# A change to a kernel

A Trainium2 kernel in Tile. Each change is traced through the code before it is run; then its result is given, and at the end why.

## The inputs

From the reference program:

~~~python
D_MODEL = 1024
BATCH = 1
SEQ = 256
DEPTH = 2
CHUNK = 64
HEAD_DIM = 128
MIX_WIDTH = D_MODEL
RET_WIDTH = MIX_WIDTH // 2
SB_WIDTH = MIX_WIDTH - RET_WIDTH
N_RET_HEADS = RET_WIDTH // HEAD_DIM
N_SB_HEADS = SB_WIDTH // HEAD_DIM
D_FF = ((8 * D_MODEL // 3 + 255) // 256) * 256
SB_BLOCK = 128
ROPE_BASE = 10000.0
EPS = 1e-6
IN_WIDTHS = (RET_WIDTH, RET_WIDTH, RET_WIDTH, RET_WIDTH, SB_WIDTH, SB_WIDTH, SB_WIDTH)
IN_WIDTH = sum(IN_WIDTHS)
IN_SPLITS = tuple(int(c) for c in np.cumsum(IN_WIDTHS)[:-1])
HEAD_DIM_2 = 64
ROPE_THETA = 10000.0
NEG_INF = -1e30
Q_BLOCK = 128
MLA_HEADS = 8
MLA_Q_RANK = 256
MLA_KV_RANK = 128
MLA_NOPE_DIM = 64
MLA_ROPE_DIM = 32
MLA_V_DIM = 64
DIL_PATTERNS = ((128, 1), (512, 4), (2048, 16))
DIL_HEADS_PER_GROUP = 4
DIL_HEADS = DIL_HEADS_PER_GROUP * len(DIL_PATTERNS)
BAND_BLOCK = 128
NA_HEADS = 8
NA_KH = 8
NA_KW = 16
GRID_W = 64
N_BRANCH = 3
D_FF_2 = -(-(8 * D_MODEL) // (3 * 256)) * 256
B_COLS = 3 * DIL_HEADS * HEAD_DIM_2
def setup_inputs(seed=0):
    out = dict(first_inputs(seed))
    for name, value in second_inputs(seed + 1).items():
        if name != "x":
            out[name + "_2"] = value
    return out
def setup_inputs(seed=0):
    import zlib
    import numpy as np
    out = dict(_drawn_inputs(seed))
    spreads = {}
    factors = {'ret_norm_g': 4.667,
     'sb_norm_g': 2.686,
     'g_mix_2': 8.0,
     'g_q_2': 8.0,
     'g_kv_2': 8.0,
     'rpb_2': 3.756,
     'g_ffn_2': 5.224,
     'g_final_2': 5.465}
    for name, (base, spread) in spreads.items():
        noise = np.random.default_rng([zlib.crc32(name.encode()), seed]).standard_normal(out[name].shape)
        drawn = base * np.exp(spread * noise) if base else spread * noise
        out[name] = __import__('jax').numpy.asarray(drawn.astype(out[name].dtype))
    for name, factor in factors.items():
        out[name] = (out[name] * factor).astype(out[name].dtype)
    return out
~~~

## The kernel

This version passes the check below. Parts that the changes do not touch are left out, as marked.

~~~python
import math
from contextlib import ExitStack
import numpy as np
import concourse.bacc as bacc
import concourse.bass as bass
import concourse.tile as tile
from concourse import mybir
from concourse.bass_utils import run_bass_kernel_spmd
F32 = mybir.dt.float32
F32R = mybir.dt.float32r
BF16 = mybir.dt.bfloat16
AF = mybir.ActivationFunctionType
# ... lines 13 to 15 left out
S = 256
D = 1024
DEPTH = 2
FF = 2816
NKT = D // 128
NFT = FF // 128
EPS = 1e-6
NEG = -1e30
CW = 1024
TOK = np.array([(p // 64) + 4 * (p % 64) for p in range(S)])
def lay_tm(w, n=512):
    k, c = w.shape
    kt = k // 128
    g = min(CW // n, kt)
    out = []
    if g == kt and CW // (n * g) > 1:
        m = CW // (n * g)
# ... lines 33 to 36 left out
    for c0 in range(0, c, n):
        for k0 in range(0, kt, g):
            a = w[k0 * 128:(k0 + g) * 128, c0:c0 + n].reshape(-1, 128, n)
            out.append(np.ascontiguousarray(a.transpose(1, 0, 2)).reshape(128, -1))
    return out
def lay_fm(w):
    return lay_tm(w, 128)
def lay_all(d):
    ch = []
    for l in range(DEPTH):
        w = d["w_in"][l]
        rq, rk, rv, rg, sq, sk, sv = (w[:, 512 * i:512 * (i + 1)] for i in range(7))
        ch += lay_tm(sv) + lay_fm(sq) + lay_fm(sk) + lay_tm(rq) + lay_tm(rk) + lay_tm(rv) + lay_tm(rg)
# ... lines 50 to 52 left out
    for l in range(DEPTH):
# ... lines 54 to 56 left out
        ch += lay_tm(qkv_b[:, :512]) + lay_fm(cq) + lay_fm(ckv)
        ch += lay_fm(np.concatenate([np.zeros((D, 64), w.dtype), kr, kr[:, 16:], kr[:, :16]], 1))
# ... lines 59 to 63 left out
        ch += lay_tm(uq, 512)
        ukv = d["w_ukv_2"][l].reshape(128, 8, 128)
        ch.append(np.concatenate([ukv[:, :, :64].reshape(128, 512), ukv[:, :, 64:].reshape(128, 512)], 1))
        ga, gb, gc = (gates[:, D * i:D * (i + 1)] for i in range(3))
        ch += lay_fm(gb) + lay_fm(qkv_c[:, :512]) + lay_fm(qkv_c[:, 512:1024]) + lay_tm(qkv_c[:, 1024:])
        ch += lay_fm(d["w_pb_2"][l]) + lay_fm(ga) + lay_fm(d["w_pa_2"][l]) + lay_fm(gc) + lay_fm(d["w_pc_2"][l])
        ch += lay_fm(d["w_o_2"][l])
        ch += lay_ffn(d["w1_2"][l], d["w3_2"][l], d["w2_2"][l])
    sizes = [c.shape[1] for c in ch]
# ... lines 73 to 80 stand in the diff
    cs = np.clip(c - 8, 0, 48)
    dr = r[None, :] - r[:, None] + 7
    dc = c[None, :] - c[:, None] + 15
    inside = (c[None, :] >= cs[:, None]) & (c[None, :] < cs[:, None] + 16)
    a = rpb[:, :, dr, np.clip(dc, 0, 30)]
    a = np.where(inside[None, None], a, np.asarray(NEG, rpb.dtype))
    return np.ascontiguousarray(a.reshape(DEPTH, 8, 2, 128, S).transpose(0, 1, 3, 2, 4))
def lay_gains(d):
    rows, at = [], {}
    for name in ("norm1_g", "norm2_g", "ret_norm_g", "sb_norm_g", "final_g", "g_mix_2", "g_q_2", "g_kv_2", "g_ffn_2", "g_final_2"):
        g = d[name].reshape(-1, 128)
        at[name] = sum(len(r) for r in rows)
        rows.append(g)
    return np.ascontiguousarray(np.concatenate(rows).T), at
# ... lines 95 to 100 left out
def constants():
# ... lines 102 to 120 left out
    cos, sin = np.concatenate([c, c], 1).T, np.concatenate([-s, s], 1).T
# ... lines 122 to 131 left out
    for d in (com, b1, b2, b3):
        at, o = {}, 0
        for k, v in d.items():
            at[k] = (o, v.shape[1])
            o += v.shape[1]
        out.append((np.ascontiguousarray(np.concatenate([v.astype(np.float32) for v in d.values()], 1)), at))
    return out
class Pair:
    def __init__(self, hi, lo):
        self.hi, self.lo = hi, lo
    def __getitem__(self, at):
# ... lines 143 to 148 stand in the diff
        self.gat = at["gains"]
        pool = lambda n, b, **k: ctx.enter_context(tc.tile_pool(name=n, bufs=b, **k))
        self.const = pool("const", 1)
        self.wp = pool("wp", 1)
        self.act = pool("act", 1)
        self.sm = pool("sm", 3)
        self.ps = pool("ps", 1, space=PSUM)
        self.k = {}
        self.next_raw = self.next_split = self.next_use = 0
        self.off = np.concatenate([[0], np.cumsum(np.array(sizes) * 128)])
        self.raw, self.pair = {}, {}
        self.left = []
        self.rope_eng = self.nc.vector
    RAW, HI, LO = 4, 6, 6
    CUT = 512
    def fetch(self, upto):
        nc = self.nc
        while self.next_raw < min(upto, len(self.sizes)):
            i = self.next_raw
            n = self.sizes[i]
            t = self.wp.tile([128, CW], F32, tag="raw", bufs=self.RAW, name="raw")
# ... lines 170 to 173 left out
    def split(self, upto):
        nc = self.nc
        while self.next_split < min(upto, len(self.sizes)):
# ... lines 177 to 180 left out
            hi = self.wp.tile([128, CW], F32R, tag="hi", bufs=self.HI, name="hi")
            lo = self.wp.tile([128, CW], F32R, tag="lo", bufs=self.LO, name="lo")
            for c in range(0, n, self.CUT):
                c = slice(c, min(n, c + self.CUT))
                nc.scalar.copy(out=hi[:, c], in_=raw[:, c])
                nc.vector.tensor_tensor(out=lo[:, c], in0=raw[:, c], in1=hi[:, c].bitcast(F32), op=ALU.subtract)
            self.pair[i] = Pair(hi, lo)
            self.next_split += 1
    def chunk(self, inner, ahead=4):
        i = self.next_use
        self.split(i + 1 + ahead)
        self.fetch(i + 4 + ahead)
        self.next_use += 1
        n = self.sizes[i]
        return self.pair.pop(i)[:, :n].rearrange("p (k n) -> p k n", n=inner)
    def mm3(self, out, l, r, start, stop):
        mm = self.nc.tensor.matmul
        mm(out, l.hi, r.hi, start=start, stop=False, skip_group_check=True)
        mm(out, l.hi, r.lo, start=False, stop=False, skip_group_check=True)
# ... lines 200 to 210 stand in the diff
            for k in range(min(g, nk - k0)):
                for i in range(2):
                    self.mm3(out[i][:, :n], xT[:, k0 + k, 128 * i:128 * (i + 1)], c[:, k, :], k0 + k == 0, k0 + k == nk - 1)
            if then and k0 == self.STATS * g:
# ... lines 215 to 243 stand in the diff
            nc.scalar.copy(out=out.hi, in_=ps)
            nc.vector.tensor_tensor(out=out.lo, in0=ps, in1=out.hi.bitcast(F32), op=ALU.subtract)
        else:
            nc.scalar.mul(out=out.hi, in_=ps, mul=scale)
# ... lines 248 to 253 stand in the diff
    def rsqrt(self, out, ssq, n):
        nc = self.nc
        w = ssq.shape[-1]
        t = self.sm.tile([128, 8], F32, tag="rs", name="rs")
        nc.vector.tensor_scalar(out=t[:, :w], in0=ssq, scalar1=1.0 / n, scalar2=EPS, op0=ALU.mult, op1=ALU.add)
        nc.gpsimd.tensor_tensor(out=out, in0=t[:, :w], in1=self.mh[:, :w], op=ALU.pow)
    def load_const(self, name, pool):
        arr = self.a[name]
        t = pool.tile([128, arr.shape[1]], F32, tag=name, name=name)
        self.nc.sync.dma_start(out=t, in_=arr)
        for k, (o, n) in self.at[name].items():
            self.k[k] = t[:, o:o + n]
    def transposes(self, src, tag):
        b = self.bank(tag).rearrange("p (k t) -> p k t", k=4)
        for k in range(4):
            self.nc.tensor.transpose(b[:, k, :], src[:, 128 * k:128 * (k + 1)], self.k["ident"])
        return b
    URGENT = 400
# ... lines 272 to 280 stand in the diff
        if n["last"]:
            self.norm_squares(n, m)
            for j in (m, m + 1):
                self.nc.scalar.mul(out=n["y"][:, j, :], in_=self.x[:, j, :], mul=n["g"][:, j:j + 1])
            return
        self.norm_pair(n, m)
        self.norm_squares(n, m)
    def norm_pair(self, n, m):
        nc = self.nc
        for j in (m, m + 1):
            x, o = self.x[:, j, :], n["T"][:, j, :]
# ... lines 292 to 295 left out
            nc.scalar.mul(out=o.hi, in_=x, mul=g)
            nc.vector.scalar_tensor_tensor(out=o.lo, in0=x, scalar=g, in1=o.hi.bitcast(F32), op0=ALU.mult, op1=ALU.subtract)
    def norm_squares(self, n, m):
        nc = self.nc
        for i, acc in enumerate(n["acc"]):
            sq = self.act.tile([128, 2, S], F32, tag="sq", bufs=2, name="sq")
            if i:
                for j in (0, 1):
                    nc.scalar.activation(out=sq[:, j, :], in_=self.x[:, m + j, :], func=AF.Square, scale=n["inner"][:, m + j:m + j + 1])
            else:
                self.squares = nc.scalar.activation(out=sq, in_=self.x[:, m:m + 2, :], func=AF.Square).ins
            s0, s1 = sq[:, 0, :], sq[:, 1, :]
# ... lines 308 to 310 left out
            if m == 0:
                nc.gpsimd.tensor_tensor(out=acc, in0=s0, in1=s1, op=ALU.add)
            else:
                for t in (s0, s1):
                    nc.gpsimd.tensor_tensor(out=acc, in0=acc, in1=t, op=ALU.add)
    def norm_sums(self, n):
        b = self.bank("pt")
        for i, acc in enumerate(n["acc"]):
            for j in range(2):
                self.mm(b[:, 2 * i + j:2 * i + j + 1], acc[:, 128 * j:128 * (j + 1)], self.k["ones"][:, 0:1], start=(i + j == 0))
        for t in n.get("rest", ()):
            for j in range(2):
                self.mm(b[:, j:j + 1], t[:, 128 * j:128 * (j + 1)], self.k["ones"][:, 0:1], start=False)
        return b
    def norm_cols(self, n):
        nc = self.nc
        b = self.norm_sums(n)
        if n["inner"] is None:
            n["rs"] = self.sm.tile([128, 2], F32, tag="rr", name="rr")
            self.rsqrt(n["rs"], b[:, 0:2], D)
            return
        r = self.sm.tile([128, 8], F32, tag="rf", name="rf")
        self.rsqrt(r[:, 0:2], b[:, 0:2], D)
        nc.gpsimd.tensor_tensor(out=r[:, 2:4], in0=r[:, 0:2], in1=r[:, 0:2], op=ALU.mult)
        nc.vector.tensor_tensor(out=r[:, 2:4], in0=b[:, 2:4], in1=r[:, 2:4], op=ALU.mult)
        self.rsqrt(r[:, 4:6], r[:, 2:4], D)
        rs = self.sm.tile([128, 2], F32, tag="rr", name="rr")
        nc.gpsimd.tensor_tensor(out=rs, in0=r[:, 4:6], in1=r[:, 0:2], op=ALU.mult)
        n["rs"], n["r"] = rs, r
    def norm_end(self, n):
# ... lines 341 to 345 left out
        R = self.act.tile([128, S], F32, tag="R", name="R")
        nc.scalar.copy(out=R, in_=rows[:, 0, :])
        for m in range(NKT):
            nc.vector.scalar_tensor_tensor(out=self.x[:, m, :], in0=self.x[:, m, :], scalar=n["inner"][:, m:m + 1], in1=rows[:, 1, :], op0=ALU.mult, op1=ALU.mult)
        return rs, R
    def add(self, b, m, n, R=None):
        nc = self.nc
        with self.tc.high_priority(offset=self.URGENT):
# ... lines 354 to 375 stand in the diff
        b = self.half("pt")
        for n, (rs, o) in enumerate(cols):
            for i in range(2):
                dg = self.act.tile([128, 128], F32, tag="diag", bufs=2, name="diag")
                nc.vector.tensor_scalar(out=dg, in0=self.k["ident"], scalar1=rs[:, o + i:o + i + 1], scalar2=None, op0=ALU.mult)
                self.mm(b[:, n, 128 * i:128 * (i + 1)], self.k["ones"], dg, start=(n + i == 0))
        return b
    def row(self, rs):
        b = self.row_bcast([(rs, 0)])
        r = self.act.tile([128, S], F32, tag="R", name="R")
        self.nc.scalar.copy(out=r, in_=b[:, 0, :])
        return r
    def ffn(self, n, nxt):
# ... lines 389 to 424 stand in the diff
        hd = 512 // nh
        v = ps.rearrange("p (h x) -> p h x", h=nh)
        bc = lambda t: t[:, hd * i:hd * (i + 1)].unsqueeze(1).to_broadcast([128, nh, hd])
        a = pool.tile([128, 512], F32, tag="p", bufs=2, name="ra")
        b = pool.tile([128, 512], F32, tag="pT", bufs=2, name="rb")
        for t, tab in ((a, cc), (b, ss)):
            nc.vector.scalar_tensor_tensor(out=t.rearrange("p (h x) -> p h x", h=nh), in0=v, scalar=rs[:, i:i + 1], in1=bc(tab), op0=ALU.mult, op1=ALU.mult)
        av, bv = (t.rearrange("p (h e d) -> p h e d", h=nh, e=2) for t in (a, b))
        self.rope_eng.tensor_tensor(out=av, in0=av, in1=bv[:, :, ::-1, :], op=ALU.add)
        return a
    def mixer1(self, l, n, nxt):
        nc = self.nc
        with self.tc.tile_pool(name="mix1", bufs=1) as pool:
            k = self.k
            xT = n["T"]
            first = self.tm(xT, NKT, then=lambda: self.norm_cols(n))
            rn, R = self.norm_end(n)
            mixT = self.pair_tile(pool, [128, NKT, S], "mixT")
# ... lines 443 to 450 left out
            def value(name, banks=None):
                t = pool.tile([128, 2, 512], F32, tag=name, name=name)
                for i, b in enumerate(banks or self.tm(xT, NKT)):
                    nc.scalar.mul(out=t[:, i, :], in_=b, mul=rn[:, i:i + 1])
                return t
            sv = value("sv", first)
            if l:
              with self.tc.issue_after(self.squares):
                self.nc.scalar.preload_act_table_set("natural_log_exp_and_others")
            sT = []
            Rb = R.unsqueeze(1).to_broadcast([128, 2, S])
# ... lines 462 to 469 stand in the diff
                c = slice(128 * h, 128 * (h + 1))
                self.mm(ov[:, 2 * e, :], w[:, 0:128], v[:, 0, c], start=(e == 0))
                self.mm(ov[:, 2 * e + 1, :], w[:, 128:256], v[:, 0, c], start=False, stop=False)
                self.mm(ov[:, 2 * e + 1, :], w[:, 256:384], v[:, 1, c], start=False)
            def heads_T(o, kt, name):
                b = self.bank("pt").rearrange("p (k t) -> p k t", k=4)
                for j in range(4):
                    nc.tensor.transpose(b[:, j, :], o[:, j, :], k["ident"])
# ... lines 478 to 481 left out
            def stick(hp):
                ov = self.bank("ov").rearrange("p (a t) -> p a t", a=4)
                for e in range(2):
                    h = 2 * hp + e
                    z = self.bank("sc")
                    zz = z[:, :384]
                    self.mm(z[:, 0:256], sk[:, h, 0:128], sq[:, h, :], stop=False)
                    self.mm(z[:, 256:384], sk[:, h, 128:256], sq[:, h, 128:256], start=False, stop=False)
                    self.mm(z[:, 0:128], self.identb, self.smaskb, start=False, stop=False)
                    self.mm(z[:, 256:384], self.identb, self.smaskb, start=False, stop=False)
                    m = pool.tile([128, 384], F32, tag="m", bufs=2, name="m")
                    na = pool.tile([128, 384], F32, tag="na", bufs=2, name="na")
                    nc.vector.tensor_scalar(out=m, in0=zz, scalar1=0.0, scalar2=None, op0=ALU.max)
                    nc.vector.scalar_tensor_tensor(out=na, in0=m, scalar=-2.0, in1=zz, op0=ALU.mult, op1=ALU.add)
                    nc.scalar.activation(out=na, in_=na, func=AF.Exp)
                    nc.scalar.activation(out=na, in_=na, func=AF.Ln, bias=k["ones"][:, 0:1])
                    mp = self.pair_tile(pool, [128, 384], "mp", bufs=2)
                    nc.vector.tensor_tensor(out=m, in0=m, in1=na, op=ALU.add)
                    nc.scalar.copy(out=mp.hi, in_=m)
                    nc.vector.tensor_tensor(out=mp.lo, in0=m, in1=mp.hi.bitcast(F32), op=ALU.subtract)
                    for t in (mp.hi, mp.lo):
                        self.mm(zz, self.tnegr, t, start=False, stop=False)
                    self.mm(z[:, 128:256], k["nones"], m[:, 256:384], start=False, stop=True)
                    w = pool.tile([128, 384], F32, tag="w", bufs=2, name="w")
                    self.last_exp = nc.scalar.activation(out=w, in_=zz, func=AF.Exp).ins
                    pv(ov, e, w, sv, h)
                q = pool.tile([128, 512], F32, tag="osq", name="osq")
                nc.scalar.activation(out=q, in_=ov.rearrange("p a t -> p (a t)"), func=AF.Square)
# ... lines 510 to 513 left out
                o = pool.tile([128, 4, 128], F32, tag="o", bufs=2, name="o")
                nc.vector.tensor_tensor(out=o, in0=ov, in1=rs.unsqueeze(2).to_broadcast([128, 4, 128]), op=ALU.mult)
# ... lines 516 to 521 left out
            for nm in ("rq", "rk"):
                t = pool.tile([128, 4, S], F32, tag=nm, name=nm)
                for i, b in enumerate(self.tm(xT, NKT)):
                    a = self.rope_tm(b, i, k["cc1"], k["ss1"], 4, pool, rn)
                    bt = self.transposes(a, "pt")
                    nc.scalar.copy(out=t[:, :, 128 * i:128 * (i + 1)], in_=bt)
# ... lines 528 to 530 left out
            def retention(hp):
                ov = self.bank("ov").rearrange("p (a t) -> p a t", a=4)
                for e in range(2):
                    h = 2 * hp + e
                    z = self.bank("sc")
                    self.mm(z[:, 0:256], rk[:, h, 0:128], rq[:, h, :])
                    self.mm(z[:, 256:384], rk[:, h, 128:256], rq[:, h, 128:256], start=False)
                    w = pool.tile([128, 384], F32, tag="w", bufs=2, name="w")
                    nc.vector.tensor_tensor(out=w, in0=z[:, :384], in1=k["dec"][:, 384 * h:384 * (h + 1)], op=ALU.mult)
                    pv(ov, e, w, rv, h)
# ... lines 541 to 543 left out
                for j in range(4):
                    nc.vector.bn_stats(out=st[:, j, :], in_=ov[:, j, :])
# ... lines 546 to 548 left out
                o = pool.tile([128, 4, 128], F32, tag="o", bufs=2, name="o")
                for j in range(4):
                    nc.vector.tensor_scalar(out=o[:, j, :], in0=ov[:, j, :], scalar1=mv[:, j, 0:1], scalar2=rs[:, j:j + 1], op0=ALU.subtract, op1=ALU.mult)
                return o
            def retention_gate(hp, o):
                gv = gt[:, :, 256 * hp:256 * (hp + 1)].rearrange("p i (h d) -> p h i d", h=2)
                ow = o.rearrange("p (h i) d -> p h i d", h=2)
                nc.vector.tensor_tensor(out=ow, in0=ow, in1=gv, op=ALU.mult)
                heads_T(o, 2 * hp, "ret_norm_g")
            os = [retention(hp) for hp in range(2)]
            gt = pool.tile([128, 2, 512], F32, tag="gt", name="gt")
            for i, b in enumerate(self.tm(xT, NKT)):
                with self.tc.issue_after(self.last_exp):
# ... lines 562 to 568 stand in the diff
                for j, b in enumerate(banks):
                    c = self.columns(4)
                    for e in range(2):
                        for kt in range(4):
                            self.mm3(b[:, e, :], c[:, e, kt, :], mixT[:, part + kt, :], part == 4 and e + kt == 0, part == 0 and kt == 3)
                    if part == 0:
                        self.add(b, 2 * j, n2)
            return n2
    def mixer2(self, l, n, nxt):
        nc = self.nc
        k = self.k
        with self.tc.tile_pool(name="mix2", bufs=1) as pool:
            xT = n["T"]
            first = self.tm(xT, NKT, then=lambda: self.norm_cols(n))
            rs, R = self.norm_end(n)
            Rb = R.unsqueeze(1).to_broadcast([128, 2, S])
            rh = self.sm.tile([128, 4], F32, tag="rh", name="rh")
            nc.gpsimd.tensor_scalar(out=rh[:, 0:2], in0=rs, scalar1=0.5, scalar2=None, op0=ALU.mult)
            nc.gpsimd.tensor_tensor(out=rh[:, 2:4], in0=rs, in1=rs, op=ALU.mult)
# ... lines 588 to 590 left out
            def qk_b(n, banks=None):
                for i, b in enumerate(banks or self.tm(xT, NKT)):
                    a = self.rope_tm(b, i, k["cc2"], k["ss2"], 8, pool, rs)
                    bt = self.transposes(a, "pt")
                    c = slice(128 * i, 128 * (i + 1))
                    nq = max(0, min(4, 6 - 4 * n))
                    if nq:
                        nc.scalar.copy(out=qd[:, 4 * n:4 * n + nq, c], in_=bt[:, :nq, :])
                    if nq < 4:
                        p0 = 4 * n + nq - 6
                        u = kdv[:, p0:p0 + 4 - nq, :, c]
                        nc.scalar.copy(out=u[0:64, :, 0, :], in_=bt[0:64, nq:, :])
                        nc.vector.tensor_copy(out=u[64:128, :, 1, :], in_=bt[64:128, nq:, :])
            qk_b(0, first)
            cq = self.fm2(xT, "sc")
            ck = self.fm2(xT, "sc")
            early = pool.tile([128, 8, S], F32, tag="mg", name="early")
            lat, sq, kr = early[:, 0:3, :], early[:, 3:6, :], early[:, 6, :]
            nc.scalar.activation(out=sq[:, 0:2, :], in_=cq, func=AF.Square)
            nc.scalar.activation(out=sq[:, 2, :], in_=ck[:, 0, :], func=AF.Square)
            for j in range(3):
                nc.scalar.mul(out=lat[:, j, :], in_=cq[:, j, :] if j < 2 else ck[:, 0, :], mul=self.gains("g_q_2", l, 2)[:, j:j + 1] if j < 2 else self.gains("g_kv_2", l, 1))
            nc.vector.tensor_tensor(out=kr, in0=ck[:, 1, :], in1=k["tabk"], op=ALU.mult)
            nc.gpsimd.tensor_tensor(out=kr, in0=kr, in1=R, op=ALU.mult)
            qk_b(1)
            st = self.bank("pt")
            for j, i in ((0, 0), (0, 1), (1, 0), (1, 1)):
                kts = (0, 1) if j == 0 else (2,)
                for m in kts:
                    self.mm(st[:, 2 * j + i:2 * j + i + 1], sq[:, m, 128 * i:128 * (i + 1)], k["ones"][:, 0:1], start=(m == 0 and i == 0), stop=m == kts[-1])
            rl = self.sm.tile([128, 4], F32, tag="rl", name="rl")
            ms = self.sm.tile([128, 4], F32, tag="ms", name="ms")
            for j, n in enumerate((256, 128)):
                c = slice(2 * j, 2 * j + 2)
                nc.vector.tensor_tensor(out=ms[:, c], in0=st[:, c], in1=rh[:, 2:4], op=ALU.mult)
                self.rsqrt(rl[:, c], ms[:, c], n)
                nc.gpsimd.tensor_tensor(out=rl[:, c], in0=rl[:, c], in1=rs, op=ALU.mult)
            qk_b(2)
            Rl = self.row_bcast([(rl, 0), (rl, 2)])
            for j in range(3):
                nc.vector.tensor_tensor(out=lat[:, j, :], in0=lat[:, j, :], in1=Rl[:, j // 2, :], op=ALU.mult)
            latT = Pair(*(pool.tile([128, 3, S], F32R, tag="lat" + t, name="lat" + t) for t in "hl"))
            nc.scalar.copy(out=latT.hi, in_=lat)
            nc.vector.tensor_tensor(out=latT.lo, in0=lat, in1=latT.hi.bitcast(F32), op=ALU.subtract)
            yT = {}
            def softmax_bank(z, scale, groups, bias=None, den=None):
# ... lines 637 to 639 left out
                p = pool.tile([128, 512], F32, tag="p", bufs=2, name="p")
# ... lines 641 to 643 left out
                else:
                    src = p
                    for e in range(n):
                        c = slice(w * e, w * (e + 1))
                        nc.vector.tensor_tensor_reduce(out=p[:, c], in0=z[:, c], in1=bias[e], op0=ALU.add, op1=ALU.max, scale=1.0, scalar=-3e38, accum_out=mx[:, e:e + 1])
                nm = self.sm.tile([128, 2], F32, tag="nm", name="nm")
                nc.vector.tensor_scalar(out=nm[:, :n], in0=mx[:, :n], scalar1=-scale, scalar2=None, op0=ALU.mult)
# ... lines 651 to 654 left out
            def p_T(p):
                b = self.transposes(p, "pt")
                t = pool.tile([128, 4, 128], F32, tag="pT", bufs=2, name="pT")
                nc.vector.tensor_copy(out=t, in_=b)
                return t
            def finish(ov, den, nh, i, name):
                rd = self.sm.tile([128, 8], F32, tag="rd", name="rd")
                nc.vector.reciprocal(out=rd[:, :nh], in_=den)
                y = pool.tile([128, 8, 64], F32, tag="y", name="y")
                nc.vector.tensor_tensor(out=y[:, :nh, :], in0=ov[:, :64 * nh].rearrange("p (h d) -> p h d", d=64), in1=rd[:, :nh].unsqueeze(2).to_broadcast([128, nh, 64]), op=ALU.mult)
                b = self.bank("pt").rearrange("p (k t) -> p k t", k=4)
                n = nh // 2
# ... lines 667 to 673 stand in the diff
                    ov = self.bank("ov")
                    den = self.sm.tile([128, 8], F32, tag="den", name="den")
                    for hp in range(4):
                        z = self.bank("sc")
                        for e in range(2):
                            h = 2 * hp + e
                            self.mm(z[:, S * e:S * (e + 1)], qT[:, qsel(h), 128 * i:128 * (i + 1)], kT[:, h, :], start=(e == 0))
                        bias = bias_of(hp, i) if bias_of else None
                        p = softmax_bank(z, scale, (0, 1), bias, [den[:, 2 * hp + e:2 * hp + e + 1] for e in range(2)])
                        t = p_T(p)
                        for e in range(2):
                            h = 2 * hp + e
                            for m in range(2):
                                self.mm(ov[:, 64 * h:64 * (h + 1)], t[:, 2 * e + m, :], v[:, m, 64 * h:64 * (h + 1)], start=(h == 0 and m == 0), stop=(m == 1))
                    finish(ov, den, 8, i, name)
            def dilated():
                for i in range(2):
                    own = slice(128 * i, 128 * (i + 1))
                    ov = self.bank("ov")
                    den = self.sm.tile([128, 8], F32, tag="den", name="den")
                    for s in range(4):
                        z = self.bank("sc")
                        self.mm(z[:, 0:256], qd[:, s // 2, own], kd[:, s, :])
                        self.mm(z[:, 256:384], qd[:, 2 + s // 2, own], kd[:, 4 + s, own], start=False)
                        self.mm(z[:, 384:512], qd[:, 4 + s // 2, own], kd[:, 8 + s, own], start=False)
                        p = softmax_bank(z, 0.125, (0,), [k["dmask"][:, 512 * i:512 * (i + 1)]], [den[:, s:s + 1]])
                        t = p_T(p)
                        for j, (m, h) in enumerate(((0, s), (1, s), (i, 4 + s), (i, 8 + s))):
                            self.mm(ov[:, 64 * s:64 * (s + 1)], t[:, j, :], vd[:, m, 64 * h:64 * (h + 1)], start=(s == 0 and j == 0), stop=(j == 3))
                    finish(ov, den[:, :4], 4, i, "b")
            bias_t = {}
            def na_bias(hp, i):
                if (hp, i) not in bias_t:
                    t = pool.tile([128, 2, S], F32, tag="bias", bufs=3, name="bias")
                    nc.sync.dma_start(out=t, in_=self.a["bias"][l, 2 * hp:2 * hp + 2, :, i, :].rearrange("h p s -> p h s"))
                    bias_t[hp, i] = t
                t = bias_t.pop((hp, i))
                return [t[:, e, :] for e in range(2)]
            def gates():
# ... lines 713 to 732 stand in the diff
                        with self.tc.high_priority(offset=self.URGENT):
                            nc.vector.tensor_tensor(out=t, in0=c, in1=t, op=ALU.add)
                            self.evac_pair(t, to[:, m:m + 2, :], scale=0.5)
            for i, b in enumerate(self.tm(xT, NKT)):
                nc.scalar.mul(out=vd[:, i, :512], in_=b, mul=rs[:, i:i + 1])
# ... lines 738 to 745 stand in the diff
            kav = ka.rearrange("p (a b) s -> p a b s", b=2)
            for e, p in ((0, slice(64, 128)), (1, slice(0, 64))):
                nc.scalar.copy(out=kav[p, :, e, :], in_=kb[p, :S].unsqueeze(1).to_broadcast([64, 4, S]))
            tq = k["tabq"].rearrange("p (a t) -> p a t", a=2)
# ... lines 750 to 756 stand in the diff
                            self.mm3(b[:, e, :], w[:, m, col], latT[:, m, :], e == 0 and m == 0, m == 1)
                    h = 4 * c + 2 * j
# ... lines 759 to 781 stand in the diff
            for i, b in enumerate(self.tm(xT, NKT)):
                nc.scalar.mul(out=vn[:, i, :], in_=b, mul=rs[:, i:i + 1])
# ... lines 784 to 794 stand in the diff
        nc = self.nc
        self.x = self.act.tile([128, NKT, S], F32, tag="x", name="x")
        nc.scalar.preload_act_table_set("natural_log_exp_and_others")
        load = lambda m: nc.sync.dma_start(out=self.x[:, m:m + 2, :], in_=self.a["x"][:, m:m + 2, :])
        load(0)
        self.gcols = self.const.tile([128, self.a["gains"].shape[1]], F32, tag="gcols", name="gcols")
        nc.sync.dma_start(out=self.gcols, in_=self.a["gains"])
        self.mh = self.const.tile([128, 8], F32, tag="mh", name="mh")
# ... lines 803 to 805 left out
        b = self.bank("ov")
        for _ in range(self.WARM):
            self.mm(b, warm[:, :128], warm)
        g2 = self.const.tile([128, NKT], F32, tag="g2", name="g2")
        nc.vector.tensor_tensor(out=g2, in0=self.gains("final_g"), in1=self.gains("g_mix_2", 0), op=ALU.mult)
# ... lines 811 to 821 left out
        with self.tc.tile_pool(name="c1", bufs=1) as pool:
            for m in range(0, NKT, 2):
# ... lines 824 to 827 left out
            for m in range(0, NKT, 2):
                self.norm_pair(n, m)
                self.split(m // 2 + 1)
            for m in range(0, NKT, 2):
# ... lines 832 to 839 left out
        with self.tc.tile_pool(name="c2", bufs=1) as pool:
# ... lines 841 to 854 left out
    def final(self, n):
# ... lines 856 to 858 left out
        R = self.row_bcast([(rs, 0)])[:, 0, :].unsqueeze(1).to_broadcast([128, 2, S])
        Rs = self.act.tile([128, S], F32, tag="R", name="R")
        nc.scalar.copy(out=Rs, in_=R[:, 0, :])
        for m in range(0, NKT, 2):
            y = n["y"][:, m:m + 2, :]
            if m == 2:
                nc.gpsimd.tensor_tensor(out=y, in0=y, in1=Rs.unsqueeze(1).to_broadcast([128, 2, S]), op=ALU.mult)
            else:
                nc.vector.tensor_tensor(out=y, in0=y, in1=R, op=ALU.mult)
            (nc.scalar if m in (2, 6) else nc.sync).dma_start(out=self.a["out"][:, m:m + 2, :], in_=y)
def arrays_of(d):
    w, sizes = lay_all(d)
    gains, gat = lay_gains(d)
    x = np.ascontiguousarray(d["x"].reshape(S, D)[TOK].T.reshape(NKT, 128, S).transpose(1, 0, 2))
    arrays = {"w": w, "x": x, "gains": gains, "bias": lay_bias(d["rpb_2"])}
    at = {"gains": gat}
# ... lines 875 to 878 left out
def build(nc, arrays, sizes, at, **kw):
    a = {n: nc.dram_tensor(n, v.shape, mybir.dt.from_np(v.dtype), kind="ExternalInput").ap() for n, v in arrays.items()}
    a["out"] = nc.dram_tensor("out", (128, NKT, S), F32, kind="ExternalOutput").ap()
# ... lines 882 to 884 left out
def unlay(got):
    out = np.empty((S, D), got.dtype)
    out[TOK] = got.transpose(1, 0, 2).reshape(D, S).T
# ... lines 888 to 890 left out
    arrays, sizes, at = arrays_of(d)
# ... lines 892 to 895 left out
~~~

## The check

Each version is built for the chip and then run in the instruction-level simulator with its race detector on. The run must end, and the outputs must be finite and agree with the reference within bounds. A version can fail by a data race, a semaphore race, a deadlock, NaN or inf, wrong values, a read of memory that it has not written, or a refusal by the build. The simulator fills memory that was never written with NaN and refuses most reads of bytes that still belong to an earlier tile. Tile gives a tile its slot at its first write; tiles of one tag take their slots in the order in which the code first writes them, while other ready work may be reordered; a deadlock over slots is found when the kernel is built. The race detector takes semaphore waits and drains, with what follows from them, as order. Queue order serves between TensorE's matmuls and transposes, except in the row-tile case below; on another engine it does not order a compute instruction's write after an earlier compute instruction's read, whatever the distance. It also counts as data races, when nothing orders them, two engines on one PSUM bank and 32-partition quadrant, reads included; two matmuls from different row tiles of one tiling mode into one bank and quadrant; and two Pool instructions in which different Q7 cores both read or both write the same 16 partitions, the cores being counted from each operand's start partition. A wait on an engine's compute instruction covers its earlier compute instructions. Most reads of SBUF or PSUM bytes last written under another tensor's name are refused, padding included.

## Change 1, to the kernel above

~~~diff
--- before.py
+++ after.py
@@ -73,8 +73,9 @@
     return np.concatenate([c.reshape(-1) for c in ch]), sizes
 def lay_ffn(wg, wu, wd):
     out = []
-    for a, b in zip(lay_fm(wg), lay_fm(wu)):
-        out += [a, b]
+    g, u = lay_fm(wg), lay_fm(wu)
+    for j in range(0, len(g), 2):
+        out += g[j:j + 2] + u[j:j + 2]
     return out + lay_fm(wd)
 def lay_bias(rpb):
     r, c = TOK // 64, TOK % 64
@@ -143,6 +144,10 @@
         return Pair(self.hi[at], self.lo[at])
     def rearrange(self, *a, **k):
         return Pair(self.hi.rearrange(*a, **k), self.lo.rearrange(*a, **k))
+class Twin(Pair):
+    def __init__(self, t):
+        super().__init__(t[:, :, 0, :], t[:, :, 1, :])
+        self.both = t
 class Net:
     def __init__(self, ctx, tc, a, sizes, at):
         self.tc, self.nc, self.a, self.sizes, self.at = tc, tc.nc, a, sizes, at
@@ -200,11 +205,14 @@
         mm(out, l.lo, r.hi, start=False, stop=stop, skip_group_check=True)
     def mm(self, out, l, r, start=True, stop=True):
         self.nc.tensor.matmul(out, l, r, start=start, stop=stop, skip_group_check=True)
-    def bank(self, tag="mm"):
-        n = {"mm": 4, "sc": 2, "pt": 1, "ov": 1}[tag]
+    def bank(self, tag):
+        n = {"sc": 2, "pt": 1, "ov": 1}[tag]
         return self.ps.tile([128, 512], F32, tag=tag, bufs=n, name=tag)
+    def banks(self):
+        return self.ps.tile([128, 2, 512], F32, tag="mm", bufs=2, name="mm")
     def tm(self, xT, nk, n=512, then=None):
-        out = [self.bank() for _ in range(2)]
+        b = self.banks()
+        out = [b[:, i, :] for i in range(2)]
         g = CW // n
         for k0 in range(0, nk, g):
             c = self.chunk(n)
@@ -215,29 +223,53 @@
                 then()
         return out
     STATS = 1
-    def fm2(self, xT, tag="mm", nk=NKT):
+    def fm2(self, xT, tag, nk=NKT):
         out = self.half(tag)
-        g = min(CW // 128, nk)
-        if CW // (128 * g) >= 2:
-            c = self.columns(g)
-            for j in range(2):
-                for k in range(nk):
-                    self.mm3(out[:, j, :], c[:, j, k, :], xT[:, k, :], j + k == 0, k == nk - 1)
-        else:
-            for j in range(2):
-                self.fm1(out[:, j, :], xT, j == 0, nk)
+        g = CW // 128
+        for j in range(2):
+            for k0 in range(0, nk, g):
+                c = self.chunk(128)
+                for k in range(min(g, nk - k0)):
+                    self.mm3(out[:, j, :], c[:, k, :], xT[:, k0 + k, :], j + k0 + k == 0, k0 + k == nk - 1)
         return out
     def columns(self, g):
         if not self.left:
             c = self.chunk(128).rearrange("p (m k) n -> p m k n", k=g)
             self.left = [c[:, m:m + 2] for m in range(0, CW // (128 * g), 2)]
         return self.left.pop(0)
-    def fm1(self, out, xT, start, nk=NKT):
+    def mmw(self, out, w, x, k, start, stop):
+        mm = self.nc.tensor.matmul
+        flat = lambda t: t.rearrange("p a t -> p (a t)")
+        mm(flat(out), w.hi, flat(x.both[:, k, :, :]), start=start, stop=False, skip_group_check=True)
+        mm(out[:, 0, :], w.lo, x.hi[:, k, :], start=False, stop=stop, skip_group_check=True)
+    def wide1(self, out, xT, nk=NKT):
         g = CW // 128
         for k0 in range(0, nk, g):
             c = self.chunk(128)
             for k in range(min(g, nk - k0)):
-                self.mm3(out, c[:, k, :], xT[:, k0 + k, :], start and k0 + k == 0, k0 + k == nk - 1)
+                self.mmw(out, c[:, k, :], xT, k0 + k, k0 + k == 0, k0 + k == nk - 1)
+    def quad(self):
+        return self.banks().rearrange("p e (a t) -> p e a t", a=2)
+    def wide2(self, xT, nk=NKT):
+        out = self.quad()
+        g = min(CW // 128, nk)
+        if CW // (128 * g) >= 2:
+            c = self.columns(g)
+            for j in range(2):
+                for k in range(nk):
+                    self.mmw(out[:, j], c[:, j, k, :], xT, k, k == 0, k == nk - 1)
+        else:
+            for j in range(2):
+                self.wide1(out[:, j], xT, nk)
+        return out
+    def second(self, b):
+        t = self.act.tile([128, 2, S], F32, tag="part", bufs=2, name="part")
+        t = t[:, :b.shape[1], :]
+        self.nc.scalar.copy(out=t, in_=b[:, :, 1, :])
+        return t
+    def whole(self, out, b):
+        self.nc.vector.tensor_tensor(out=out, in0=b[:, :, 0, :], in1=self.second(b), op=ALU.add)
+        return out
     def evac_pair(self, ps, out, scale=None):
         nc = self.nc
         if scale is None:
@@ -248,6 +280,8 @@
             nc.vector.scalar_tensor_tensor(out=out.lo, in0=ps, scalar=scale, in1=out.hi.bitcast(F32), op0=ALU.mult, op1=ALU.subtract)
     def pair_tile(self, pool, shape, name, bufs=1):
         return Pair(*(pool.tile(shape, F32R, tag=name + e, name=name + e, bufs=bufs) for e in "hl"))
+    def twin_tile(self, pool, k, name):
+        return Twin(pool.tile([128, k, 2, S], F32R, tag=name, name=name))
     def gains(self, name, l=0, n=NKT):
         o = self.gat[name] + n * l
         return self.gcols[:, o:o + n]
@@ -272,9 +306,9 @@
     def norm_start(self, g, natural=False, inner=None, last=False):
         n = {"g": g, "natural": natural, "inner": inner, "last": last}
         if last:
-            n["y"] = self.act.tile([128, NKT, S], F32, tag="xTh", name="y")
+            n["y"] = self.act.tile([128, NKT, S], F32, tag="xT", name="y")
         else:
-            n["T"] = self.pair_tile(self.act, [128, NKT, S], "xT")
+            n["T"] = self.twin_tile(self.act, NKT, "xT")
         n["acc"] = [self.act.tile([128, S], F32, tag=f"acc{j}", name="acc") for j in range(2 if inner is not None else 1)]
         return n
     def norm_part(self, n, m):
@@ -354,22 +388,30 @@
             x = self.x[:, m:m + 2, :]
             if R is not None:
                 t = self.act.tile([128, 2, S], F32, tag="sq", bufs=2, name="t")
-                nc.vector.tensor_tensor(out=t, in0=b, in1=R.unsqueeze(1).to_broadcast([128, 2, S]), op=ALU.mult)
-                b = t
-            nc.vector.tensor_tensor(out=x, in0=b, in1=x, op=ALU.add)
+                self.whole(t, b)
+                nc.vector.tensor_tensor(out=t, in0=t, in1=R.unsqueeze(1).to_broadcast([128, 2, S]), op=ALU.mult)
+                nc.vector.tensor_tensor(out=x, in0=t, in1=x, op=ALU.add)
+            elif len(b.shape) == 4:
+                t = self.second(b)
+                nc.vector.tensor_tensor(out=x, in0=b[:, :, 0, :], in1=x, op=ALU.add)
+                nc.vector.tensor_tensor(out=x, in0=t, in1=x, op=ALU.add)
+            else:
+                nc.vector.tensor_tensor(out=x, in0=b, in1=x, op=ALU.add)
             self.norm_part(n, m)
     def add_last(self, b, j, n, R):
         nc = self.nc
         x = self.x[:, j, :]
         with self.tc.high_priority(offset=self.URGENT):
-            t = self.act.tile([128, S], F32, tag="sq", bufs=2, name="t")
-            nc.vector.tensor_tensor(out=t, in0=b, in1=R, op=ALU.mult)
+            t = self.act.tile([128, 1, S], F32, tag="sq", bufs=2, name="t")
+            self.whole(t, b)
+            t = t[:, 0, :]
+            nc.vector.tensor_tensor(out=t, in0=t, in1=R, op=ALU.mult)
             nc.vector.tensor_tensor(out=x, in0=t, in1=x, op=ALU.add)
             sq = self.act.tile([128, S], F32, tag=f"sql{j}", name="sq")
             nc.scalar.activation(out=sq, in_=x, func=AF.Square)
             n.setdefault("rest", []).append(sq)
             nc.scalar.mul(out=n["y"][:, j, :], in_=x, mul=n["g"][:, j:j + 1])
-    def half(self, tag="mm"):
+    def half(self, tag):
         return self.bank(tag).rearrange("p (a t) -> p a t", a=2)
     def row_bcast(self, cols):
         nc = self.nc
@@ -389,36 +431,38 @@
         nc = self.nc
         with self.tc.tile_pool(name="ffn", bufs=1) as pool:
             xT = n["T"]
-            hT = self.pair_tile(pool, [128, NFT, S], "hT")
+            hT = self.twin_tile(pool, NFT, "hT")
             for j in range(NFT // 2):
-                G, U = self.half(), self.half()
-                for e in range(2):
-                    self.fm1(G[:, e, :], xT, e == 0)
-                    self.fm1(U[:, e, :], xT, e == 0)
-                    if j + e == 0:
-                        self.norm_cols(n)
+                G = self.wide2(xT)
+                U = self.quad()
+                self.wide1(U[:, 0], xT)
+                if j == 0:
+                    self.norm_cols(n)
+                self.wide1(U[:, 1], xT)
                 if j == 0:
                     rs, R = self.norm_end(n)
                     Rb = R.unsqueeze(1).to_broadcast([128, 2, S])
                 t = pool.tile([128, 2, S], F32, tag="t", bufs=2, name="t")
-                nc.vector.tensor_tensor(out=t, in0=G, in1=Rb, op=ALU.mult)
+                self.whole(t, G)
+                nc.vector.tensor_tensor(out=t, in0=t, in1=Rb, op=ALU.mult)
                 nc.scalar.activation(out=t, in_=t, func=AF.Silu)
                 h = pool.tile([128, 2, S], F32, tag="h2", bufs=2, name="h2")
-                nc.vector.tensor_tensor(out=h, in0=U, in1=t, op=ALU.mult)
-                o = hT[:, 2 * j:2 * j + 2, :]
-                nc.scalar.copy(out=o.hi, in_=h)
-                nc.vector.tensor_tensor(out=o.lo, in0=h, in1=o.hi.bitcast(F32), op=ALU.subtract)
+                self.whole(h, U)
+                nc.vector.tensor_tensor(out=h, in0=h, in1=t, op=ALU.mult)
+                hi, lo = (hT.both[:, 2 * j:2 * j + 2, e, :] for e in range(2))
+                nc.scalar.copy(out=hi, in_=h)
+                nc.vector.tensor_tensor(out=lo, in0=h, in1=hi.bitcast(F32), op=ALU.subtract)
             n2 = nxt()
             for m in range(0, NKT, 2):
                 if n2["last"] and m == NKT - 2:
                     break
-                self.add(self.fm2(hT, nk=NFT), m, n2, R)
+                self.add(self.wide2(hT, nk=NFT), m, n2, R)
             else:
                 return n2
-            for j in (NKT - 2, NKT - 1):
-                b = self.bank()[:, :S]
-                self.fm1(b, hT, True, NFT)
-                self.add_last(b, j, n2, R)
+            b = self.quad()
+            for j in (0, 1):
+                self.wide1(b[:, j], hT, NFT)
+                self.add_last(b[:, j:j + 1], NKT - 2 + j, n2, R)
             return n2
     def rope_tm(self, ps, i, cc, ss, nh, pool, rs):
         nc = self.nc
@@ -462,8 +506,9 @@
             for nm, sc in (("sq", 128 ** -0.5), ("sk", 1.0)):
                 t = pool.tile([128, 4, S], F32, tag=nm, name=nm)
                 for j in range(2):
-                    b = self.fm2(xT)
-                    nc.vector.scalar_tensor_tensor(out=t[:, 2 * j:2 * j + 2, :], in0=b, scalar=sc, in1=Rb, op0=ALU.mult, op1=ALU.mult)
+                    u = t[:, 2 * j:2 * j + 2, :]
+                    self.whole(u, self.wide2(xT))
+                    nc.vector.scalar_tensor_tensor(out=u, in0=u, scalar=sc, in1=Rb, op0=ALU.mult, op1=ALU.mult)
                 sT.append(t)
             sq, sk = sT
             def pv(ov, e, w, v, h):
@@ -562,7 +607,7 @@
                     nc.scalar.activation(out=gt[:, i, :], in_=b, func=AF.Silu, scale=rn[:, i:i + 1])
             for hp in range(2):
                 retention_gate(hp, os[hp])
-            banks = [self.half() for _ in range(NKT // 2)]
+            banks = [t[:, i, :].rearrange("p (a t) -> p a t", a=2) for t in [self.banks() for _ in range(NKT // 4)] for i in range(2)]
             for part in (4, 0):
                 if part == 0:
                     n2 = nxt()
@@ -667,7 +712,7 @@
                 for j in range(n):
                     nc.tensor.transpose(b[:, j, :], y[:, 2 * j:2 * j + 2, :].rearrange("p h d -> p (h d)"), k["ident"])
                 if name not in yT:
-                    yT[name] = self.pair_tile(pool, [128, 4, S], "yT")
+                    yT[name] = self.twin_tile(pool, 4, "yT")
                 self.evac_pair(b[:, :n, :], yT[name][:, :n, 128 * i:128 * (i + 1)])
             def wide(name, qT, kT, v, qsel, scale, bias_of):
                 for i in range(2):
@@ -713,20 +758,23 @@
                 out = []
                 for m in range(0, NKT, 2):
                     t = pool.tile([128, 2, S], F32, tag="th", bufs=4, name="th")
-                    nc.vector.tensor_tensor(out=t, in0=self.fm2(xT), in1=Rb, op=ALU.mult)
+                    self.whole(t, self.wide2(xT))
+                    nc.vector.tensor_tensor(out=t, in0=t, in1=Rb, op=ALU.mult)
                     nc.scalar.activation(out=t, in_=t, func=AF.Tanh, scale=0.5)
                     out.append(t)
                 return out
             mg = pool.tile([128, NKT, S], F32, tag="mg", name="mg")
             def branch(name, nk, th, to=None):
                 for m in range(0, NKT, 2):
-                    b = self.fm2(yT[name], nk=nk)
+                    b = self.wide2(yT[name], nk=nk)
                     c = mg[:, m:m + 2, :]
                     if name == "b":
-                        nc.vector.scalar_tensor_tensor(out=c, in0=th[m // 2], scalar=1.0, in1=b, op0=ALU.add, op1=ALU.mult)
+                        self.whole(c, b)
+                        nc.vector.scalar_tensor_tensor(out=c, in0=th[m // 2], scalar=1.0, in1=c, op0=ALU.add, op1=ALU.mult)
                         continue
                     t = pool.tile([128, 2, S], F32, tag="bias", bufs=3, name="mt")
-                    nc.vector.scalar_tensor_tensor(out=t, in0=th[m // 2], scalar=1.0, in1=b, op0=ALU.add, op1=ALU.mult)
+                    self.whole(t, b)
+                    nc.vector.scalar_tensor_tensor(out=t, in0=th[m // 2], scalar=1.0, in1=t, op0=ALU.add, op1=ALU.mult)
                     if to is None:
                         nc.gpsimd.tensor_tensor(out=c, in0=c, in1=t, op=ALU.add)
                     else:
@@ -738,8 +786,8 @@
             for i, b in enumerate(self.tm(xT, NKT, 256)):
                 nc.scalar.mul(out=vd[:, i, 512:], in_=b[:, :256], mul=rs[:, i:i + 1])
             dilated()
-            qa = pool.tile([128, 8, S], F32, tag="qa", name="qa")
-            ka = pool.tile([128, 8, S], F32, tag="ka", name="ka")
+            qk = pool.tile([128, 8, 2, S], F32, tag="qk", name="qk")
+            qa, ka = qk[:, :, 0, :], qk[:, :, 1, :]
             va = pool.tile([128, 2, 512], F32, tag="va", name="va")
             kb = self.bank("pt")
             self.mm(kb[:, :S], k["sel"], kr)
@@ -750,7 +798,7 @@
             for c in range(2):
                 w = self.chunk(512)
                 for j in range(2):
-                    b = self.bank().rearrange("p (a t) -> p a t", a=2)
+                    b = self.banks()[:, 0, :].rearrange("p (a t) -> p a t", a=2)
                     for e in range(2):
                         for m in range(2):
                             col = slice(128 * (2 * j + e), 128 * (2 * j + e + 1))
@@ -759,23 +807,26 @@
                     nc.vector.tensor_tensor(out=qa[:, h:h + 2, :], in0=b, in1=tq, op=ALU.mult)
             w = self.chunk(512)
             for j in range(2):
-                b = self.half()
+                b = self.banks()[:, 0, :].rearrange("p (a t) -> p a t", a=2)
                 for e in range(2):
                     self.mm3(b[:, e, :], w[:, 0, 128 * (2 * j + e):128 * (2 * j + e + 1)], latT[:, 2, :], e == 0, True)
                 for e, p in ((0, slice(0, 64)), (1, slice(64, 128))):
                     nc.scalar.copy(out=kav[p, 2 * j:2 * j + 2, e, :], in_=b[p])
+            b = self.banks()
             for i in range(2):
-                b = self.bank()
-                self.mm3(b, latT[:, 2, 128 * i:128 * (i + 1)], w[:, 1, :], True, True)
-                nc.scalar.copy(out=va[:, i, :], in_=b)
+                self.mm3(b[:, i, :], latT[:, 2, 128 * i:128 * (i + 1)], w[:, 1, :], True, True)
+                nc.scalar.copy(out=va[:, i, :], in_=b[:, i, :])
             wide("a", qa, ka, va, lambda h: h, 96 ** -0.5, None)
             thb = gates()
             qn = pool.tile([128, 4, S], F32, tag="qd", name="qn")
             vn = pool.tile([128, 2, 512], F32, tag="vd", name="vn")
             for j in range(2):
-                nc.vector.scalar_tensor_tensor(out=qn[:, 2 * j:2 * j + 2, :], in0=self.fm2(xT), scalar=0.125, in1=Rb, op0=ALU.mult, op1=ALU.mult)
+                u = qn[:, 2 * j:2 * j + 2, :]
+                self.whole(u, self.wide2(xT))
+                nc.vector.scalar_tensor_tensor(out=u, in0=u, scalar=0.125, in1=Rb, op0=ALU.mult, op1=ALU.mult)
             for j in range(2):
-                b = self.fm2(xT)
+                b = pool.tile([128, 2, S], F32, tag="th", bufs=4, name="kn")
+                self.whole(b, self.wide2(xT))
                 u = kdv[:, 2 * j:2 * j + 2, :, :]
                 nc.vector.tensor_tensor(out=u[0:64, :, 0, :], in0=b[0:64], in1=Rb[0:64], op=ALU.mult)
                 nc.vector.tensor_tensor(out=u[64:128, :, 1, :], in0=b[64:128], in1=Rb[64:128], op=ALU.mult)
@@ -784,11 +835,11 @@
             wide("c", qn, kd, vn, lambda h: h // 2, 1.0, na_bias)
             branch("b", 2, thb)
             branch("a", 4, gates())
-            mT = Pair(*(pool.tile([128, NKT, S], F32R, tag=t, name="mT") for t in ("qa", "ka")))
+            mT = self.twin_tile(pool, NKT, "qk")
             branch("c", 4, gates(), mT)
             n2 = nxt()
             for m in range(0, NKT, 2):
-                self.add(self.fm2(mT), m, n2)
+                self.add(self.wide2(mT), m, n2)
             return n2
     WARM = 12
     def run(self, stop=99):
~~~

### Trace

1. The hunks in order.
   - `lay_ffn`: weight chunk order becomes g, g, u, u.
   - `Twin`: a Pair over one tile [128, k, 2, S], hi and lo interleaved.
   - `bank`, `banks`, `tm`: tag "mm" becomes two tiles of [128, 2, 512] in place of four of [128, 512].
   - `fm2` always takes chunk by chunk; `mmw`, `wide1`, `quad`, `wide2` are new; `second` and `whole` are new with tag "part" (2 buffers).
   - `twin_tile`, `norm_start`: tag "xT" replaces "xTh"/"xTl".
   - `add`, `add_last`, `ffn`: evacuation through `whole`/`second`.
   - mixer1: sq/sk through `wide2`; the output banks are cut from two `banks()` tiles.
   - mixer2: tag "yT" is a twin; gates and branch use `whole`; `qa`/`ka` become one "qk" tile; kv uses `banks()`; qn uses `wide2`; the keys of branch c go through a new tile with tag "th"; `mT` is a twin on "qk".

2. Chunk order. For w1, k=1024 gives kt=8, g=8 and 1024/(128·8)=1, so there is one chunk per 128 columns, 22 of them. In trip j=0, `G = self.wide2(xT)` takes two g chunks (the else arm, because CW//(128·8)=1) and the two `wide1(U[:, e])` take u, u. Trips 5 and 10 do the same with g[10:12] and g[20:22]. For w2, kt=22 gives chunks of 8, 8 and 6 k tiles; `min(g, nk - k0)` gives 8, 8, 6. The orders agree.

3. `mmw` shapes. `x.both[:, k, :, :]` is [128, 2, 256], flat 512 contiguous columns; `out` is one [128, 2, 256] bank, 2 KiB. Is 512 columns legal? The Trainium skill's PSUM page allows an output of up to 512 fp32 in one bank, so yes. The product is hi·hi in half 0 and hi·lo in half 1; then `w.lo` with `x.hi` adds to half 0. The sum of the halves is the three terms of `mm3`.

4. Flags. `start` is true only at k==0 on the first wide matmul of a bank, which covers all 512 columns; the following lo matmul finds bits set and adds. In `wide2` each j has its own bank, so start at k==0 for j=1 does not clear j=0. This closes on `out[:, j]` indexing dimension e, which is 2 KiB.

5. PSUM total: mm 2·2 + sc 2 + pt 1 + ov 1 = 8 banks, exactly what exists.

6. `whole`: ScalarE copies `b[:, :, 1, :]` to "part", then VectorE adds `b[:, :, 0, :]` and that copy. There is one PSUM input, and the VectorE read depends on the copy, so the two engines do not meet in a bank. `add_last` with j=0 reads bank 0 while TensorE writes bank 1: different banks. Written names: "part" is sliced to `b.shape[1]` and written over the same slice before the read.

7. `add`. `b.shape` of mixer1's banks is [128, 2, 256], length 3, so the last arm runs; mixer2's `wide2` gives length 4 and takes the `second` arm; ffn passes R and takes `whole`. Each arm has matching shapes [128, 2, 256].

8. mixer1 output banks: two `banks()` tiles give j=0..3 as (t0,0), (t0,1), (t1,0), (t1,1). Both slots are held until `add`. The gate's `tm` before them is evacuated by ACT first, and nothing between takes "mm". This closes.

9. Space. "xT" is 8·2·256·4 = 16 KiB against 8+8; "qk" is 16 KiB against 8+8; "yT" is 8 KiB against 4+4; "hT" is unchanged in sum. Growth is "part", 2·2 KiB = 4 KiB per partition. The total cannot be formed from the printed lines.

10. "yT" has one buffer for three names. Tile "a" cannot be first written before `branch("b", 2, thb)` has read tile "b". Does that block? Branch b needs its weights, `thb`, "mm" and "mg", none of which comes from `wide("a")` or `wide("c")`; ready work may be reordered, so branch b may run early. This works while every earlier user of "mm" can finish without branch b.

11. That condition is tested on the "mm" users between `thb = gates()` and `branch("b", ...)`: qn j=0, 1, keys j=0, 1, then the vn `tm`, then branch b. qn writes `u`, a slice of `qn` with tag "qd", whose earlier user `qd` is read by `dilated`, and the scores of `dilated` do not depend on branch b. So qn gets through.

12. The keys: `b = pool.tile([128, 2, S], F32, tag="th", bufs=4, name="kn")`. Who holds "th"? `gates()` makes one "th" tile for each m in 0, 2, 4, 6: four tiles, four slots. `out.append(t)` returns them as `thb`. Their last readers are the lines `in0=th[m // 2]` in `branch("b", 2, thb)`, which is after `wide("c", ...)` in the code. kn j=0 is therefore the fifth tile of a four-slot tag; its first write is the add in `whole` and needs `thb[0]` released.

13. Can branch b m=0 run first and release `thb[0]`? It needs `self.wide2(yT[name], nk=nk)`, a "mm" tile. Call the "mm" tiles K0 and K1 (keys), V (vn), B0 (branch b m=0). They are first written in code order K0, K1, V, B0, with two slots.
   - K0 and K1 take both slots, after qn's are released. Their matmuls and the ScalarE copies into the two "part" buffers can run.
   - K0's remaining reader is `tensor_tensor(out=out, in0=b[:, :, 0, :], ...)` with out = kn j=0, which waits for a "th" slot. So K0 is not released.
   - K1's remaining reader writes kn j=1, which also waits for a "th" slot.
   - V waits for K0's slot; B0 comes after V.
   - `thb[0]` waits for B0's evacuation.

   The cycle is: kn → thb[0] → branch b → B0 → V → K0 → kn.

14. Could a slot of either tag be free by another path? The earlier code used PSUM `b = self.fm2(xT)` directly for the keys and took no "th" tile there, so the wait is new. "th" has no further buffer: both calls say `bufs=4`, in the same pool and tag. The release of a tile depends on all its accessors, and `thb[0]` has the one in branch b. `kn` is also before branch b in code, so its place in the tag order is fixed. "part" adds a second closed path: both buffers are held by the K0 and K1 adds, and branch b's `second` needs one.

15. Remaining places. `mT` on tag "qk" waits for `wide("a")`'s reads of `qa`/`ka`, which depend through yT on branch b; with branch b free that ends, so it adds no fault of its own. `final` uses `n["y"]` on "xT", 8 KiB in a 16 KiB slot, all written before its reads in the printed lines.

16. Weighing. The arithmetic, banks and chunk order hold. The slot cycle of step 13 is met on every schedule: four live "th" tiles and a fifth first written before their only releasing readers, which sit behind it in the "mm" order. The forecast is a deadlock over slots, found when the kernel is built.

Verdict before the run: it deadlocks (chance of passing: 4 in 100).

### Result

The version deadlocked.

~~~text
DeadlockException: Deadlock detected!
Tile bias_8132 (needed by I-8133, InstDMACopy from kernel.py::753) is waiting for a slot of tag 'bias' (without tag= or offset=, a tile's tag is its name) of pool 'mix2' (bufs=3); all of that tag's slots are held by bias_8060, bias_8084, bias_8108.
Tile pt_7449 (needed by I-7450, InstMatmult from kernel.py::303) is waiting for a slot of tag 'pt' (without tag= or offset=, a tile's tag is its name) of pool 'ps' (bufs=1); all of that tag's slots are held by pt_7429.
Tile yT_7434 (needed by I-7435, InstTensorCopy from kernel.py::276) is waiting for a slot of tag 'yT' (without tag= or offset=, a tile's tag is its name) of pool 'mix2' (bufs=1); all of that tag's slots are held by yT_7128.
Tile p_7485 (needed by I-7489, InstActivation from kernel.py::698) is waiting for a slot of tag 'p' (without tag= or offset=, a tile's tag is its name) of pool 'mix2' (bufs=2); all of that tag's slots are held by p_7443, p_7464.
Tile kn_7862 (needed by I-7914, InstTensorTensor from kernel.py::271) is waiting for a slot of tag 'th' of pool 'mix2' (bufs=4); all of that tag's slots are held by th_7534, th_7589, th_7644, th_7699.
Tile mm_7972 (needed by I-7981, InstMatmult from kernel.py::203) is waiting for a slot of tag 'mm' (without tag= or offset=, a tile's tag is its name) of pool 'ps' (bufs=2); all of that tag's slots are held by mm_7863, mm_7918.
Tile hi_8013 (needed by I-8015, InstTensorCopy from kernel.py::190) is waiting for a slot of tag 'hi' (without tag= or offset=, a tile's tag is its name) of pool 'wp' (bufs=6); all of that tag's slots are held by hi_7864, hi_7888, hi_7919, hi_7943, hi_7973, hi_7993.
Tile raw_8039 (needed by I-8040, InstDMACopy from kernel.py::176) is waiting for a slot of tag 'raw' (without tag= or offset=, a tile's tag is its name) of pool 'wp' (bufs=4); all of that tag's slots are held by raw_7949, raw_7979, raw_7999, raw_8019.
[cut]
~~~

## Trying a fix

Steps 12 and 13 already found this fault. `kn_7862` waits for tag 'th', whose four slots are held by `th_7534` to `th_7699`, the tiles of `thb`. `mm_7972` waits while `mm_7863` and `mm_7918`, the two key products, hold both 'mm' slots. One repair is a tag free of branch b.

~~~diff
--- before.py
+++ after.py
@@ -826,5 +826,5 @@
                 nc.vector.scalar_tensor_tensor(out=u, in0=u, scalar=0.125, in1=Rb, op0=ALU.mult, op1=ALU.mult)
             for j in range(2):
-                b = pool.tile([128, 2, S], F32, tag="th", bufs=4, name="kn")
+                b = pool.tile([128, 2, S], F32, tag="bias", bufs=3, name="kn")
                 self.whole(b, self.wide2(xT))
                 u = kdv[:, 2 * j:2 * j + 2, :, :]
~~~

Tag 'bias' has tiles of the same 2 KiB, and its printed users, `na_bias` and `mt`, come after the keys. Each `kn` is released by its two writes into `kdv`, which wait only for `dilated`. Then K0 and K1 free 'mm' and 'part', and branch b runs. No space is added. The wait of `wide("c")` on 'yT' stays as it was, with one 'bias' slot left for `mt`. A hidden second deadlock, or a space total that the cut lines exceed, is the remaining risk. Chance of passing: 82 in 100.

The patched version passed the check.

The run confirms that slots free of branch b let the build finish and the outputs agree. The patched version was not run on a chip. The patch cures the fault. It gives up an overlap: the second and third `na_bias` loads now wait for a `kn` slot. "which wait only for `dilated`" is too narrow, since both writes also read `kn` and `Rb`. A tag of its own for `kn` would serve where space allows; that was not tried.

## Why change 1 failed

A tile whose first write needs a slot of a full tag waits for the release of a tile in that tag. If the releasing reader comes later in the code and itself waits, for a slot or for data, on the work that is held up, no order of the work resolves it. Here it waits for a PSUM slot that the held-up work keeps occupied. The rule comes from the check's text: tiles of one tag are first written in code order, and a slot is given at the first write.

Before the change the keys read `b = self.fm2(xT)` straight from PSUM, so they needed no "th" slot.

On a chip. The build stops while the instructions are being ordered, so no program exists and nothing reaches a chip.

The trace in hindsight. Steps 12 and 13 decide the case, and both hold. Step 10's remark that the "yT" tile of "a" must wait for branch b is borne out by yT_7434 waiting on yT_7128. Step 14's "part" path does not appear in the printed message; in the patched version the key adds can finish, so those buffers are released. Step 9 could not form a space total; the patched version has the same growth and was built.

To carry over. When a change gives a staging tile an existing tag, count the tiles of that tag still live there, and check whether their releasing readers come later in the code and wait, directly or through other tiles, for data or for a slot of any tag that the held-up staging keeps from them.
